# A change to a kernel

A Trainium2 kernel in raw Bass. Each change is traced through the code before it is run; then its result is given, and at the end why.

## The inputs

From the reference program:

~~~python
D_MODEL = 1024
BATCH = 1
SEQ = 256
DEPTH = 1
DEC_BATCH = 8
DEC_SEQ = 1
PAST_LEN = 2048
PAGE_SIZE = 128
GDN_HEADS = 8
GDN_DK = 128
GDN_DV = 128
QK_DIM = GDN_HEADS * GDN_DK
V_DIM = GDN_HEADS * GDN_DV
QKV_CH = 2 * QK_DIM + V_DIM
SHORT_CONV = 4
CHUNK = 64
CONF_CH = D_MODEL // 2
CONF_K = 31
N_EXPERTS = 32
TOP_K = 4
D_FF = D_MODEL
SWIGLU_LIMIT = 7.0
SWIGLU_ALPHA = 1.702
PLE_DIM = 256
NORM_EPS = 1e-6
LN_EPS = 1e-5
OFF_Q = 0
OFF_K = OFF_Q + QK_DIM
OFF_V = OFF_K + QK_DIM
OFF_Z = OFF_V + V_DIM
OFF_BETA = OFF_Z + V_DIM
OFF_A = OFF_BETA + GDN_HEADS
OFF_GLU = OFF_A + GDN_HEADS
OFF_GATE = OFF_GLU + 2 * CONF_CH
IN_COLS = OFF_GATE + 2 * D_MODEL
kernel_name = "hybrid_gdn_conformer_moe_step"
~~~

The reference program's inputs, by name, type and shape:

~~~text
x_prompt: float32 [1, 256, 1024]
x_sample: float32 [8, 1, 1024]
p_prompt: float32 [1, 1, 256, 256]
p_sample: float32 [1, 8, 1, 256]
state_gdn: float32 [1, 8, 8, 128, 128]
state_qkv_conv: float32 [1, 8, 3, 3072]
state_conf_conv: float32 [1, 8, 30, 512]
norm_mix: float32 [1, 1024]
w_in: float32 [1, 1024, 7184]
conv_qkv_w: float32 [1, 4, 3072]
a_log: float32 [1, 8]
dt_bias: float32 [1, 8]
gdn_norm: float32 [1, 128]
w_gdn_out: float32 [1, 1024, 1024]
conf_dw_w: float32 [1, 31, 512]
conf_dw_b: float32 [1, 512]
conf_ln_g: float32 [1, 512]
conf_ln_b: float32 [1, 512]
w_conf_out: float32 [1, 512, 1024]
w_out: float32 [1, 1024, 1024]
norm_ffn: float32 [1, 1024]
w_router: float32 [1, 1024, 32]
b_router: float32 [1, 32]
w_gate_up: float32 [1, 32, 1024, 2048]
b_gate_up: float32 [1, 32, 2048]
w_down: float32 [1, 32, 1024, 1024]
b_down: float32 [1, 32, 1024]
norm_ple: float32 [1, 1024]
w_ple_gate: float32 [1, 1024, 1024]
w_ple_proj: float32 [1, 256, 1024]
norm_final: float32 [1024]
~~~

## The kernel

This version passes the check below. Parts that the changes do not touch are left out, as marked.

~~~python
import concourse.bass as bass
from concourse import mybir
from contextlib import ExitStack
FP32 = mybir.dt.float32
FP32R = mybir.dt.float32r
INT32 = mybir.dt.int32
ALU = mybir.AluOpType
ACT = mybir.ActivationFunctionType
AX = mybir.AxisListType
P = 128
D = 1024
KD = D // P
TP, TS = 256, 8
T = TP + TS
H = 8
# ... lines 16 to 81 left out
BLOCK_OF = {(what, i): n for n, (what, i, _) in enumerate(BLOCKS)}
# ... lines 83 to 94 left out
BLOCKS32 = [(slice(0, 32), slice(32, 64)), (slice(64, 96), slice(96, 128))]
# ... lines 96 to 98 left out
EARLY = {(0, 0): ["par1"], (0, 1): ["par2", "par0"], (1, 0): ["ba"], (1, 2): ["hist0"], (2, 0): ["sp"], (2, 1): ["hist1"],
         (2, 2): ["ln"], (3, 0): ["x00", "x01"], (3, 1): ["gT"], (3, 2): ["gbt"], (4, 0): ["x10", "x11"], (4, 1): ["gct"],
# ... lines 101 to 111 left out
def _timetable():
    out = []
    for n in range(N_BLOCKS + 1):
        for third in range(3):
            out.append(("block", n, third))
            out += [("early", name, 0) for name in EARLY.get((n, third), [])]
            for g, start in enumerate(GDN_STARTS):
# ... lines 119 to 133 left out
SEMAPHORES = """consts x_loaded params_loaded ba_loaded late_loaded bd_loaded rows_loaded squares rstd_ready
 gain_loaded wr_loaded xroot xn_act xn_dve
 act_order dve_order pool_order conv_ready silu_sig qkv_ready sample_acc sample_sig u_ready z_sig
 gates_in b_high bias_ready e1_ready sp_in ln_ready expa gT_ready esc_in gcF_ready nsq nrm dec_diff
# ... lines 138 to 146 left out
        self.engine, self.sems, self.own = engine, sems, own
        self.count = {}
    def __call__(self, instruction, name=None):
# ... lines 150 to 153 left out
def build(nc, a, out):
    with ExitStack() as ctx:
        def sbuf(name, shape, dt=FP32):
            return ctx.enter_context(nc.sbuf_tensor(name, shape, dt))
        s = {n: ctx.enter_context(nc.semaphore(n)) for n in SEMAPHORES}
        first = {n: ctx.enter_context(nc.semaphore("e_" + n)) for n in EXPERT_SEMAPHORES}
        more = {n: ctx.enter_context(nc.semaphore("m_" + n)) for n in EXPERT_SEMAPHORES}
# ... lines 161 to 181 left out
        at = 24 * T
# ... lines 183 to 197 left out
        zT = carve(big, 0, H, T)
# ... lines 199 to 206 left out
        outputs = sbuf("outputs", [P, (H + 5) * T])
        oT = carve(outputs, 0, H, T)
# ... lines 209 to 214 left out
        aT = carve(lent, CONF + CB * T + 24 * (TS * HIST + 11), KD, T)
        bias = moe[0:2 * NE, 0:2 * D]
        x_slots = carve(lent, 2 * D, KD, SLOTS)
        hT = carve(lent, 2 * D + KD * SLOTS, KD, SLOTS)
        up = carve(conf, 0, CB, 286)
        us = carve(conf, CB * 286, CB, TS, CK)
        conf_sq = carve(conf, 0, CB, T)
        w_ple = carve(lent, 2 * D + 2 * KD * SLOTS, 2, D)
        pieces = carve(outputs, H * T, 5, T)
        raw = pieces[:, 0, :]
        acc = pieces[:, 1, :]
        sig = pieces[:, 2, :]
        xg = oT
        lq, sq_sum, sq_last = pieces[:, 0, :], pieces[:, 1, :], pieces[:, 2, :]
        sq = [pieces[:, 3, :], pieces[:, 4, :]]
        b_down = carve(outputs, H * T, D)[0:NE]
        vals = [pieces[:, 3, :], pieces[:, 4, :]]
        acc_odd = sbuf("acc_odd", [P, TP])
        accs = [acc[:, 0:TP], acc_odd[:]]
        sacc = sbuf("sacc", [P, 6, TS])
        stmp = sbuf("stmp", [P, 6, TS])
        hist_w = sbuf("hist_w", [P, 6, TS, HIST])
        par = sbuf("par", [P, 45])
        wconv = sbuf("wconv", [P, 4, 24])
        wdw = sbuf("wdw", [P, CK, CB])
        ident = sbuf("ident", [P, P])
        ones = sbuf("ones", [P, P])
# ... lines 242 to 248 stand in the diff
        order = sbuf("order", [1, NE], INT32)
# ... lines 250 to 257 stand in the diff
        gct = sbuf("gct", [P, 4, H])
        esc = sbuf("esc", [P, 4, H])
        eg = sbuf("eg", [P, 2, T])
        beta_s = sbuf("beta_s", [P, 2, TS])
        qk_s = sbuf("qk_s", [P, 2, TS])
        sv = sbuf("sv", [P, 2, TS])
        ostd = sbuf("ostd", [P, 2, T])
        st = sbuf("st", [P, 2, TS, P])
        krow = sbuf("krow", [P, P])
        vbd = sbuf("vbd", [P, 4, P])
        k_wide, w_wide, u_wide = sbuf("k_wide", [P, 4, 32]), sbuf("w_wide", [P, 4, 4, 33]), sbuf("u_wide", [P, 4, 4, 9])
        sfin = sbuf("sfin", [P, 2, P])
        qrow = sbuf("qrow", [CK - 1, 4 * P])
        pT = sbuf("pT", [P, 2, T])
        wr = sbuf("wr", [P, KD, NE])
        wba = vbd[:].rearrange("p r v -> p (r v)")[:, 0:KD * (32 + H)].rearrange("p (k c) -> p k c", k=KD)
        gain_mix = sbuf("gain_mix", [P, KD])
        x_sum = sbuf("x_sum", [P, 4])
        x_rstd = sbuf("x_rstd", [P, 4])
        brt = sbuf("brt", [TB, NE])
        eps = sbuf("eps", [P, 2])
        flag = sbuf("flag", [1, 1], INT32)
        slots = st[:].rearrange("p a b c -> p (a b c)")
        at = [0]
        def small(*shape):
            v = carve(slots, at[0], *shape)
            n = 1
            for x in shape:
# ... lines 286 to 302 left out
        before = small(TB)[0:TB]
# ... lines 304 to 314 left out
        bank = [ctx.enter_context(nc.psum_tensor(f"bank{i}", [P, 512], FP32)) for i in range(8)]
# ... lines 316 to 322 left out
        for names in EARLY.values():
            for name in names:
                early += {"gct": ["gct", "gcf"], "sp": [], "ln": [], "gT": [], "esc": []}.get(name, [name])
        for i, n in enumerate(early):
# ... lines 327 to 362 left out
        for i, b in enumerate((1, 5, 6, 7, 1, 0, 1, 0)):
# ... lines 364 to 373 left out
        def fill_done(name, instruction):
            instruction.then_inc(filled[uses[name][0]], 1)
# ... lines 376 to 390 left out
        for n, (kind, i) in enumerate(stream):
# ... lines 392 to 415 left out
        def _(sp):
            def load(dst, src, name):
                sp.dma_start(dst, src).then_inc(s[name], 16)
# ... lines 419 to 427 left out
            def load_rows():
                for o, c in ((0, OFF_BETA), (32, OFF_A)):
                    load(wba[:, :, o:o + H], w_in[:, c:c + H].rearrange("(k p) c -> p k c", p=P), "ba_loaded")
# ... lines 431 to 437 left out
            def load_rest():
                load(wr[:], a["w_router"][0].rearrange("(k p) c -> p k c", p=P), "wr_loaded")
                load(brt[:], a["b_router"][0:1, :].broadcast_to([TB, NE]), "wr_loaded")
# ... lines 441 to 447 left out
            def load_chunk(e, c, slot, sems):
                if c < KD:
                    dst, src = ring[:, slot, :], w_gu[e, c * P:(c + 1) * P, :]
                else:
                    r = 2 * P * (c - KD)
                    dst = ring[:, slot, :].rearrange("p (k d) -> p k d", k=2)
                    src = w_dn[e, r:r + 2 * P, :].rearrange("(p k) d -> p k d", k=2)
                sp.dma_start(dst, src).then_inc(sems[slot], 16)
# ... lines 456 to 463 left out
            for n, (kind, i) in enumerate(stream):
# ... lines 465 to 467 left out
                if kind == "in":
                    src = cols(w_in, i)
                elif kind == "conf":
                    src = cols(a["w_conf_out"][0], 512 * i, 512)
                elif kind == "gdn":
                    src = cols(a["w_gdn_out"][0], 256 * i)
                else:
                    src = cols(a["w_out"][0], 256 * i)
                sp.dma_start(chunk_view(kind, slot), src).then_inc(loaded[slot], 16)
                if n in between:
                    between[n]()
                if n == EXPERTS_EARLY:
                    wait_drained(sp, "o.3")
                    wait_drained(sp, "s2.3")
                    wait_drained(sp, f"ob.{H // 2 - 1}")
                    sp.wait_ge(s["kbg_ready"], H)
# ... lines 484 to 513 left out
            for t in range(NTB):
                for h in range(2):
                    wait_drained(sp, f"y{t}{h}")
                    side = slice(512 * h, 512 * (h + 1))
                    lo, hi = t * TB, min((t + 1) * TB, TP)
                    sp.dma_start(out[0][0, lo:hi, side], hm_tok[0:hi - lo, t, side]).then_inc(s["outs"], 16)
                    if t == NTB - 1:
                        sp.dma_start(out[1].rearrange("b s d -> (b s) d")[:, side],
                                     hm_tok[TP - lo:TB, t, side]).then_inc(s["outs"], 16)
# ... lines 523 to 528 left out
        def chunk(v, c):
            return v[:, c * CHUNK:(c + 1) * CHUNK]
        @block.tensor
        def _(pe):
            mm, tr = nc.tensor.matmul, nc.tensor.transpose
            pe.wait_ge(s["consts"], 2)
# ... lines 535 to 538 left out
            fill_done("gain", tr(b[:, 0:KD], stage[0:KD, 3, :], ident[0:KD, 0:KD]))
            def x_transposes(name, src, t, h):
                w = P if t < 2 else TS
                b = to_fill(pe, name)
                for i in range(4):
                    k = 4 * h + i
                    last = tr(b[:, i * w:(i + 1) * w], src[0:w, t, k * P:(k + 1) * P], ident[0:w, 0:w])
# ... lines 546 to 557 left out
            def early_step(name):
                if name[:3] == "par":
                    pe.wait_ge(s["params_loaded"], 16 * PARAM_DMAS)
                    i = int(name[3])
                    rows = (45, 96, 124)[i]
                    b = to_fill(pe, name)
                    fill_done(name, tr(b[:, 0:rows], stage[0:rows, i, :], ident[0:rows, 0:rows]))
                elif name[0] == "x":
                    x_transposes(name, xs, int(name[1]), int(name[2]))
                elif name[:4] == "hist":
                    pe.wait_ge(s["rows_loaded"], 16 * ROW_DMAS)
                    b = to_fill(pe, name)
                    for m in range(12):
                        kind, h = QKV_ORDER[12 * int(name[4]) + m]
                        c0 = kind * D + h * P
                        last = tr(b[:, m * R:(m + 1) * R], hist_rows[:, c0:c0 + P], ident[0:R, 0:R])
                    fill_done(name, last)
                elif name[:2] == "ch":
                    b = to_fill(pe, name)
                    for m in range(CB):
                        last = tr(b[:, m * 120:(m + 1) * 120], conf_rows[0:120, int(name[2]), m * P:(m + 1) * P],
                                  ident[0:120, 0:120])
                    fill_done(name, last)
                elif name == "pT":
                    b = to_fill(pe, name)
                    for t in range(2):
                        for k in range(2):
                            last = tr(b[:, k * TP + t * P:k * TP + (t + 1) * P], ps_tok[:, t, k * P:(k + 1) * P], ident[:])
                    fill_done(name, last)
                elif name == "pTs":
                    b = to_fill(pe, name)
                    for k in range(2):
                        last = tr(b[:, k * TS:(k + 1) * TS], ps_tok[0:TS, 2, k * P:(k + 1) * P], ident[0:TS, 0:TS])
                    fill_done(name, last)
                elif name == "ba":
                    pe.wait_ge(s["ba_loaded"], 16 * 2)
                    pe.wait_ge(s["consts"], CONSTS)
                    b = to_fill(pe, name)
                    for k in range(KD):
                        last = mm(b[0:32 + H, 0:T], wba[:, k, :], aT[:, k, :], start=k == 0, stop=k == KD - 1)
                    fill_done(name, last)
                elif name == "gbt":
# ... lines 600 to 607 stand in the diff
                    b = to_fill(pe, "gct")
                    for i in range(4):
                        last = mm(b[:, i * H:(i + 1) * H], (causal if i < 2 else ones)[:], gbt[:, i % 2, :], start=True, stop=True)
                    fill_done("gct", last)
                    b = to_fill(pe, "gcf")
                    for c in range(2):
                        last = mm(b[0:H, c * CHUNK:(c + 1) * CHUNK], gbt[:, c, :], causal[:], start=True, stop=True)
                    fill_done("gcf", last)
            def products4(name, lhs, rhs):
                b = to_fill(pe, name)
                for i in range(4):
                    last = mm(b[:, i * P:(i + 1) * P], lhs(i), rhs(i), start=True, stop=True)
                fill_done(name, last)
            def transposes4(name, src):
                b = to_fill(pe, name)
                for i in range(4):
                    last = tr(b[:, i * P:(i + 1) * P], src(i), ident[:])
                fill_done(name, last)
            def gdn_step(g, step):
                def name(x):
                    return f"{x}.{g}"
                AT, Dm, DT, M, QKT, kd, vb, dec, kb, kbg, qg, S1, nsq, nstd = work[g % 2]
                vn, osq = M, kb
                if step in SAMPLE_STEPS:
                    sample_step(g, *SAMPLE_STEPS[step])
                elif step == "norm":
                    pe.wait_ge(s["nsq"], g + 1)
                    for i in range(4):
                        b = to_fill(pe, name(f"n{i}"))
                        fill_done(name(f"n{i}"), mm(b[:, 0:T], ones[:], nsq[:, i, :], start=True, stop=True))
                elif step == "bcast":
                    pe.wait_ge(s["gcF_ready"], 1)
# ... lines 640 to 648 stand in the diff
                    products4(name("AT"), lambda i: chunk(k_of(g, i // 2), i % 2), lambda i: chunk(kb[:, i // 2, :], i % 2))
                    products4(name("QK"), lambda i: chunk(k_of(g, i // 2), i % 2), lambda i: chunk(q_of(g, i // 2), i % 2))
                elif step == "tokens":
                    transposes4(name("kt"), lambda i: chunk(k_of(g, i // 2), i % 2))
                    transposes4(name("vt"), lambda i: chunk(v_of(g, i // 2), i % 2))
                elif step == "t1":
                    pe.wait_ge(s["DT0_ready"], g + 1)
                    transposes4(name("T1"), lambda i: DT[:, i, :])
                elif step == "ad4":
                    wait_drained(pe, name("dm3"))
                    b = to_fill(pe, name(step))
                    for i in range(4):
                        for r, e in BLOCKS32:
                            last = mm(b[e, 32 * i:32 * (i + 1)], AT[r, i, e], Dm[r, i, r], start=True, stop=True)
                    fill_done(name(step), last)
                elif step == "dm4":
                    wait_drained(pe, name("ad4"))
                    wait_drained(pe, name("tr3"))
                    b = to_fill(pe, name(step))
                    for i in range(4):
                        for r, e in BLOCKS32:
                            last = mm(b[e, 32 * i:32 * (i + 1)], DT[e, i, e], M[e, i, 0:32], start=True, stop=True)
                    fill_done(name(step), last)
                elif step == "dt4":
                    b = to_fill(pe, name(step))
                    for i in range(4):
                        for r, e in BLOCKS32:
                            last = mm(b[r, 32 * i:32 * (i + 1)], M[e, i, 0:32], DT[e, i, e], start=True, stop=True)
# ... lines 677 to 695 left out
                elif step[:2] == "dm":
                    lv = int(step[2])
                    wait_drained(pe, name(f"ad{lv}"))
                    if lv:
                        wait_drained(pe, name(f"tr{lv - 1}"))
                    products4(name(step), lambda i: DT[:, i, :], lambda i: M[:, i, :])
                elif step[:2] == "tr":
# ... lines 703 to 722 left out
                elif step == "ks":
# ... lines 724 to 726 left out
                    for j in range(2):
                        last = mm(b[:, j * P:(j + 1) * P], chunk(kbg[:, j, :], 1), S1[:, j, :], start=True, stop=True)
                    fill_done(name(step), last)
                elif step == "o":
                    wait_drained(pe, name("QK"))
                    b = to_fill(pe, name(step))
                    for j in range(2):
                        o = 2 * j * P
                        mm(b[:, o:o + P], vn[:, 2 * j, :], QKT[:, 2 * j, :], start=True, stop=True)
                        mm(b[:, o + P:o + 2 * P], S1[:, j, :], chunk(qg[:, j, :], 1), start=True, stop=False)
# ... lines 737 to 743 left out
            def sample_step(g, step, j):
                h = 2 * g + j
                if step == "kap":
# ... lines 747 to 749 left out
                    fill_done(f"kap.{g}", tr(b[:, P:2 * P], k_wide[:].rearrange("p q i -> p (q i)"), ident[:]))
                elif step == "skq":
# ... lines 752 to 756 left out
                    for r in range(4):
                        cols = slice(r * P, (r + 1) * P)
# ... lines 759 to 761 left out
                        for q in range(4):
                            last = mm(b[32 * q:32 * q + 8, cols], u[:, q, 8 * r:8 * (r + 1)], ident[:], start=False, stop=True)
                    fill_done(f"skq.{g}", last)
                elif step == "ob":
                    wait_drained(pe, f"skq.{g}")
                    b = to_fill(pe, f"ob.{g}")
                    own = ident[:].rearrange("p (q c) -> p q c", c=32)[:, :, 4:8]
# ... lines 769 to 771 left out
                elif step == "kv":
                    wait_drained(pe, f"kap.{g}")
                    wait_drained(pe, f"skq.{g}")
                    for i in range(2):
                        b = to_fill(pe, f"kv{i}.{h}")
                        rows = slice(32 * (2 * j + i), 32 * (2 * j + i) + 4)
                        fill_done(f"kv{i}.{h}", mm(b[:], krow[rows, :], vbd[rows, :, :].rearrange("b i v -> b (i v)"),
                                                   start=True, stop=True))
            for kind, n, x in TIMETABLE:
# ... lines 781 to 800 left out
                elif kind == "conf_rows":
                    pe.wait_ge(s["u_ready"], 8)
                    bb = to_fill(pe, f"crow{n}")
                    for i in range(CB):
                        if n == 0:
                            last = tr(bb[0:30, i * P:(i + 1) * P], up[:, i, 256:286], ident[:])
                        else:
                            last = tr(bb[0:TS, i * P:(i + 1) * P], us[:, i, :, CK - 1], ident[:])
                    fill_done(f"crow{n}", last)
                elif kind == "tail":
# ... lines 811 to 813 left out
                    for i in range(4):
                        m = QKV_ORDER.index(divmod(4 * n + i, H))
                        last = tr(bb[0:11, i * P:(i + 1) * P], tail[:, m, :], ident[:])
# ... lines 817 to 840 left out
            dense("ba", "gdn", 2, H, lambda k: oT[:, k, :])
            pe.wait_ge(s["mix"], KD)
            def tokens_of(k):
                pe.wait_ge(s["xg_ready"], k + 1)
                for j in range(NTB):
                    name = f"hm{2 * j + k // 4}"
                    b = to_fill(pe, name) if k % 4 == 0 else bank[uses[name][0]][:]
                    x = tr(b[0:TB, (k % 4) * P:(k % 4 + 1) * P], xg[:, k, j * TB:(j + 1) * TB], ident[:])
# ... lines 849 to 853 left out
            def raw_logits(b, k):
                q = slice(NE * (k % 4), NE * (k % 4 + 1))
# ... lines 856 to 873 left out
            for j in range(NTB):
                cols_j = slice(j * TB, (j + 1) * TB)
# ... lines 876 to 884 left out
            pe.wait_ge(s["consts"], CONSTS + 2)
# ... lines 886 to 890 left out
            mm(b[0:TB, NE:3 * NE], ones[0:TB, 0:TB], sel[:, 0, :].unsqueeze(1).broadcast_to([TB, 2, NE]), start=False, stop=False)
# ... lines 892 to 922 left out
            def group(sm, sems, prefilled, n, kind, first, last_one, end=False, ple=False):
                at = n * PAIR_ROUNDS
                tiles = TILES[id(kind)]
                last_tiles = [max(i for i, tile in enumerate(tiles) if tile[0] == x) for x in range(2)]
# ... lines 927 to 934 left out
                for c in range(KD):
                    for x in range(2):
                        wait_loaded(sems, prefilled, at, 2 * c + x)
                    for t in range(4):
                        for i, (x, lo, hi) in enumerate(tiles):
# ... lines 940 to 956 left out
                for h in range(2):
                    pe.wait_ge(sm["hid"], n * 2 + h + 1)
                    for i in range(4):
                        k = 4 * h + i
                        rows_of = gbuf[:, 2 * P * (k // 2):2 * P * (k // 2 + 1)].rearrange("s (p two) -> s two p", two=2)
                        last = tr(bank[h][:, i * P:(i + 1) * P], rows_of[:, k % 2, :], ident[:])
# ... lines 963 to 971 left out
                for c in range(CHUNKS - KD):
# ... lines 973 to 976 left out
                    for k in range(2):
                        m = 2 * c + k
                        for t in range(2):
                            for i, (x, lo, hi) in enumerate(tiles):
# ... lines 981 to 989 left out
            def gated_by_slot(sm, n, first):
# ... lines 991 to 993 left out
                for j in range(NTB):
                    last = tr(bank[2][0:SLOTS, j * TB:(j + 1) * TB], gated[:, j, :], ident[0:TB, 0:TB])
# ... lines 996 to 1010 left out
            for j in range(NTB):
                last = tr(b[0:NE, j * TB:(j + 1) * TB], gates[:, j, :], ident[0:TB, 0:TB])
# ... lines 1013 to 1045 left out
            def final_tokens(k):
                pe.wait_ge(s["xg_ready"], 2 * KD + k + 1)
                for t in range(NTB):
                    name = f"y{t}{k // 4}"
                    b = to_fill(pe, name) if k % 4 == 0 else bank[uses[name][0]][:]
                    x = tr(b[0:TB, (k % 4) * P:(k % 4 + 1) * P], x3g[:, k, t * TB:(t + 1) * TB], ident[:])
# ... lines 1052 to 1072 left out
            for t in range(NTB):
                cols_t = slice(t * TB, (t + 1) * TB)
# ... lines 1075 to 1078 left out
        def _(act):
            tell = Teller(act, s, "act_order")
            A = nc.scalar.activation
            def out_of(instruction, name):
                instruction.then_inc(drain_sem(name), 1)
                wait_drained(act, name)
            def load(dst, src, name):
                act.dma_start(dst, src).then_inc(s[name], 16)
# ... lines 1087 to 1093 left out
            act.wait_ge(s["consts"], 1)
# ... lines 1095 to 1104 left out
            out_of(nc.scalar.copy(gain_mix[:], to_drain(act, "gain")[:, 0:KD]), "gain")
            for h in range(2):
                b = to_drain(act, f"xn0{h}")
                for i in range(4):
                    k = 4 * h + i
                    x = A(aT[:, k, 0:P], b[:, i * P:(i + 1) * P], ACT.Copy, scale=gain_mix[:, k:k + 1])
                out_of(x, f"xn0{h}")
            def early_step(name):
                if name == "par0":
                    out_of(nc.scalar.copy(par[:], to_drain(act, "par0")[:, 0:45]), "par0")
                elif name == "par1":
                    b = to_drain(act, "par1")
                    for t in range(4):
                        i = nc.scalar.copy(wconv[:, t, :].rearrange("p (g k j) -> p k g j", g=4, k=3),
                                           b[:, 24 * t:24 * (t + 1)].rearrange("p (k g j) -> p k g j", k=3, g=4))
                    out_of(i, "par1")
                elif name == "par2":
                    out_of(nc.scalar.copy(wdw[:].rearrange("p t b -> p (t b)"), to_drain(act, "par2")[:, 0:CK * CB]), "par2")
                elif name[0] == "x" and name[2] == "0":
                    t = int(name[1])
                    w = P if t < 2 else TS
                    b = to_drain(act, name)
                    out_of(nc.scalar.copy(xT[:, 0:4, t * P:t * P + w], b[:, 0:4 * w].rearrange("p (k t) -> p k t", k=4)), name)
                elif name == "pT":
                    b = to_drain(act, name)
                    out_of(nc.scalar.copy(pT[:, :, 0:TP], b[:].rearrange("p (k t) -> p k t", k=2)), name)
                elif name == "pTs":
                    b = to_drain(act, name)
# ... lines 1133 to 1139 stand in the diff
                    tell(A(small8[:, 2:3], small8[:, 0:1], ACT.Exp), "expa")
                    act.wait_ge(s["sp_in"], 1)
                    tell(A(tmp8b, tmp8b, ACT.Exp), "e1_ready")
                elif name == "ln":
                    act.wait_ge(s["gates_in"], 1)
                    tell(A(tmp8b, tmp8b, ACT.Ln), "ln_ready")
                elif name == "gbt":
                    out_of(nc.scalar.copy(gbt[:].rearrange("p i h -> p (i h)"), to_drain(act, "gbt")[:, 0:4 * H]), "gbt")
                elif name == "esc":
                    act.wait_ge(s["esc_in"], 1)
                    tell(A(esc[:], esc[:], ACT.Exp))
            def squares(dst, wait):
                for k in range(KD):
                    wait(k)
                    A(dst[:, k, :], xT[:, k, :], ACT.Square).then_inc(s["squares"], 1)
            def root(dst, name, scale, e=0):
                act.wait_ge(s["consts"], CONSTS)
                b = to_drain(act, name)
                out_of(A(dst, b[:, 0:T], ACT.Sqrt, bias=eps[:, e:e + 1], scale=scale), name)
            def log(dst, name, scale):
                b = to_drain(act, name)
                out_of(A(dst, b[:, 0:T], ACT.Ln, bias=eps[:, 0:1], scale=scale), name)
            def gdn_step(g, step):
                def name(x):
                    return f"{x}.{g}"
                AT, Dm, DT, M, QKT, kd, vb, dec, kb, kbg, qg, S1, nsq, nstd = work[g % 2]
                vn, osq = M, kb
                if g and step in ("nsq", "decay"):
# ... lines 1168 to 1180 left out
                elif step == "ob":
                    b = to_drain(act, f"ob.{g}")
                    out_of(nc.scalar.copy(oT[:, 2 * g:2 * g + 2, TP:T], b[:, 0:2 * TS].rearrange("p (j i) -> p j i", j=2)), f"ob.{g}")
                elif step in SCALE_STEPS:
                    wait_drained(act, f"skq.{g}")
                    j, i0 = divmod(4 * SCALE_STEPS.index(step), TS)
                    for i in range(i0, i0 + 4):
                        x = A(st[:, j, i, :], st[:, j, i, :], ACT.Copy, scale=eg[:, j, TP + i:TP + i + 1])
# ... lines 1189 to 1200 left out
                elif step == "decay":
# ... lines 1202 to 1204 left out
                    for j in range(2):
                        b = to_drain(act, name(f"bcg{j}"))
                        act.wait_ge(s["dec_diff"], 4 * g + 2 * j + 2)
                        out_of(A(eg[:, j, :], b[:, 0:T], ACT.Exp), name(f"bcg{j}"))
# ... lines 1209 to 1219 left out
                elif step in ("ad4", "dm4", "dt4"):
                    b = to_drain(act, name(step))
                    for r, e in BLOCKS32:
                        rows = r if step == "dt4" else e
                        x = b[rows, 0:P].rearrange("p (i c) -> p i c", i=4)
                        if step == "ad4":
                            x = A(M[rows, :, 0:32], x, ACT.Copy)
                        else:
                            x = A(Dm[rows, :, r] if step == "dm4" else DT[rows, :, e], x, ACT.Copy, scale=-1.0)
# ... lines 1229 to 1236 left out
                elif step[:2] == "tr":
# ... lines 1238 to 1245 left out
                elif step == "o":
                    b = to_drain(act, name(step))
                    out_of(nc.scalar.copy(oT[:, 2 * g:2 * g + 2, 0:TP], b[:].rearrange("p (j t) -> p j t", j=2)), name(step))
# ... lines 1249 to 1259 left out
            for kind, n, x in TIMETABLE:
                if kind == "block" and x == 0:
                    what, i = BLOCKS[n - 2][:2] if n >= 2 else (None, 0)
                    if what == "qkv":
                        act.wait_ge(s["conv_ready"], i + 1)
                        tell(A(sig[:, 0:TP], accs[i % 2], ACT.Sigmoid), "silu_sig")
                    what, i = BLOCKS[n - 3][:2] if n >= 3 else (None, 0)
                    if what == "qkv" and i % 6 == 5:
                        act.wait_ge(s["sample_acc"], i // 6 + 1)
                        tell(A(stmp[:], sacc[:], ACT.Sigmoid), "sample_sig")
# ... lines 1270 to 1274 left out
                    if what == "val":
                        if i >= 2:
                            act.wait_ge(s["u_ready"], 2 * (i - 1))
                        else:
                            act.wait_ge(s["gcF_ready"], 1)
                        out_of(nc.scalar.copy(vals[i % 2], b[:, 0:T]), name)
                    elif what == "sig":
                        if i:
                            act.wait_ge(s["u_ready"], 2 * i)
                        else:
                            act.wait_ge(s["gcF_ready"], 1)
                        out_of(A(rstd[:], b[:, 0:T], ACT.Sigmoid), name)
                    elif what == "qkv":
                        if i:
                            act.wait_ge(s["conv_ready"], i)
                        else:
                            act.wait_ge(s["consts"], CONSTS)
                        tell(nc.scalar.copy(raw[:, HIST:HIST + TP], b[:, 0:TP]))
# ... lines 1293 to 1296 left out
                        A(accs[i % 2], b[:, 0:TP], ACT.Copy, scale=wconv[:, HIST, i:i + 1])
                        out_of(nc.scalar.copy(tail[:, i, :], b[:, TP - HIST:T]), name)
                    elif what == "z":
# ... lines 1300 to 1303 left out
                        tell(A(rstd[:], b[:, 0:T], ACT.Sigmoid), "z_sig")
                    else:
                        dst = gaT if what == "ga" else gbT
                        out_of(A(dst[:, i, :], b[:, 0:T], ACT.Sigmoid), name)
# ... lines 1308 to 1311 left out
                elif kind in ("conf_rows", "tail"):
                    name = f"crow{n}" if kind == "conf_rows" else f"tail{n}"
                    rows = (30 if n == 0 else TS) if kind == "conf_rows" else 11
# ... lines 1315 to 1317 left out
                    out_of(nc.scalar.copy(qrow[0:rows, :], b[0:rows, :]), name)
# ... lines 1319 to 1331 left out
                elif kind == "conf" and n == "sig":
                    act.wait_ge(s["caff"], 1)
                    tell(A(conf_sq, cv[:], ACT.Sigmoid), "csig")
# ... lines 1335 to 1369 left out
            def group(sm, n, used, first, last_one, ple=False):
# ... lines 1371 to 1376 left out
                for h in range(2):
                    act.wait_ge(sm["gate_in"], n * 2 + h + 1)
                    A(gsig[:, 512 * h:512 * (h + 1)], gbuf[:, 512 * h:512 * (h + 1)], ACT.Sigmoid,
# ... lines 1380 to 1412 left out
            tell(A(small8[:, 3:4], small8[:, 0:1], ACT.Sigmoid))
            for i in range(KD):
                wait_drained(act, f"pg{i}")
                A(ple_gate[i % 2], ple_gate[i % 2], ACT.Sigmoid).then_inc(s["ple_sig"], 1)
# ... lines 1417 to 1434 left out
        def _(dve):
            v = nc.vector
            tell = Teller(dve, s, "dve_order")
            def out_of(instruction, name):
                instruction.then_inc(drain_sem(name), 1)
                wait_drained(dve, name)
# ... lines 1441 to 1452 left out
            for t in (1, 2):
                w = P if t < 2 else TS
                for h in range(2):
                    b = to_drain(dve, f"xn{t}{h}")
                    out_of(v.tensor_tensor(aT[:, 4 * h:4 * h + 4, t * P:t * P + w],
                                           b[:, 0:4 * w].rearrange("p (k t) -> p k t", k=4),
                                           gain_mix[:, 4 * h:4 * h + 4].unsqueeze(2).broadcast_to([P, 4, w]), ALU.mult), f"xn{t}{h}")
            def early_step(name):
                if name[0] == "x" and name[2] == "1":
                    t = int(name[1])
                    w = P if t < 2 else TS
                    b = to_drain(dve, name)
                    out_of(v.tensor_copy(xT[:, 4:8, t * P:t * P + w], b[:, 0:4 * w].rearrange("p (k t) -> p k t", k=4)), name)
                elif name[:4] == "hist":
                    i = int(name[4])
                    b = to_drain(dve, name)
                    out_of(v.tensor_copy(hist[:, 12 * i:12 * (i + 1), :].rearrange("p m r -> p (m r)"), b[:, 0:12 * TS * HIST]), name)
                elif name[:2] == "ch":
                    i = int(name[2])
                    b = to_drain(dve, name)
                    for m in range(CB):
                        c = v.tensor_copy(us[:, m, 4 * i:4 * i + 4, 0:CK - 1],
                                          b[:, 120 * m:120 * (m + 1)].rearrange("p (b t) -> p b t", b=4))
                    out_of(c, name)
                elif name == "sp":
                    wait_drained(dve, "ba")
                    dve.wait_ge(s["params_loaded"], 16 * PARAM_DMAS)
                    tell(v.tensor_scalar(tmp8, tmp8, small8[:, 1:2], None, ALU.add))
                    tell(v.tensor_scalar(tmp8b, tmp8, -1.0, None, ALU.mult))
                    tell(v.tensor_tensor(tmp8b, tmp8b, tmp8, ALU.min), "sp_in")
                elif name == "ln":
                    dve.wait_ge(s["e1_ready"], 1)
                    tell(v.tensor_scalar(tmp8b, tmp8b, 1.0, None, ALU.add), "gates_in")
                elif name == "gT":
                    dve.wait_ge(s["ln_ready"], 1)
# ... lines 1488 to 1501 stand in the diff
                return b[:].rearrange("p (i c) -> p i c", i=4)
            def each4(x):
                return x.unsqueeze(1).broadcast_to([P, 4, P])
            def gdn_step(g, step):
                def name(x):
                    return f"{x}.{g}"
                AT, Dm, DT, M, QKT, kd, vb, dec, kb, kbg, qg, S1, nsq, nstd = work[g % 2]
                vn, osq = M, kb
                q2, k2 = qkvT[:, 6 * g:6 * g + 2, :], qkvT[:, 6 * g + 2:6 * g + 4, :]
                if step in SAMPLE_STEPS:
                    sample_step(g, *SAMPLE_STEPS[step])
                elif step == "nrm":
                    if g >= 2:
                        wait_drained(dve, f"o.{g - 2}")
                    dve.wait_ge(s["inverse_norms"], g + 1)
                    tell(v.scalar_tensor_tensor(q2, q2, float(P) ** -0.5, nstd[:, 0:2, :], ALU.mult, ALU.mult), "nrm")
                    tell(v.tensor_tensor(k2, k2, nstd[:, 2:4, :], ALU.mult), "nrm")
                    for j in range(2):
                        b = to_drain(dve, name(f"bcb{j}"))
                        tell(v.tensor_tensor(kb[:, j, :], k_of(g, j), b[:, 0:T], ALU.mult), "kb_ready")
                        out_of(v.tensor_copy(beta_s[:, j, :], b[:, TP:T]), name(f"bcb{j}"))
                elif step == "decay":
                    for j in range(2):
                        h = 2 * g + j
                        b = to_drain(dve, name(f"bcg{j}"))
                        for c in range(2):
                            tell(v.tensor_scalar(dec[:, 2 * j + c, :], chunk(b, c), gct[:, c, h:h + 1], 0.0,
                                                 ALU.subtract, ALU.min), "dec_diff")
# ... lines 1530 to 1534 left out
                elif step == "scores":
                    b = to_drain(dve, name("AT"))
                    tell(v.tensor_tensor(four(DT), b[:], four(DT), ALU.mult))
                    tell(v.tensor_tensor(DT[:], DT[:], each4(ident[:]), ALU.add), "DT0_ready")
# ... lines 1539 to 1572 left out
            def sample_step(g, step, j):
                h = 2 * g + j
                kbg, qg = work[g % 2][9], work[g % 2][10]
                qs, ks, vs = (qkvT[:, 6 * g + 2 * i:6 * g + 2 * i + 2, TP:T] for i in range(3))
                kbgs, qgs = by_tile(kbg[:, :, TP:T]), by_tile(qg[:, :, TP:T])
# ... lines 1578 to 1598 left out
            def conv_taps(i, first_tap, end):
                wait_drained(dve, proj_of("qkv", i))
                x = accs[i % 2]
                for t in range(first_tap, end):
                    tell(v.scalar_tensor_tensor(x, raw[:, t:t + TP], wconv[:, t, i:i + 1], x, ALU.mult, ALU.add),
                         "conv_ready" if t == HIST - 1 else None)
            def sample_conv(g, part):
                b = slice(6 * g, 6 * g + 6)
                hh = hist[:, b, :].rearrange("p m (b t) -> p m b t", t=HIST)
                w = wconv[:, :, b]
                if part == "history":
                    w = w[:, 0:HIST, :].rearrange("p t m -> p m t").unsqueeze(2).broadcast_to([P, 6, TS, HIST])
                    tell(v.tensor_tensor(hist_w[:], hh, w, ALU.mult))
                    tell(v.tensor_reduce(sacc[:], hist_w[:], AX.X, ALU.add))
                else:
                    w = w[:, HIST, :].unsqueeze(2).broadcast_to([P, 6, TS])
                    tell(v.tensor_tensor(stmp[:], tail[:, b, HIST:11], w, ALU.mult))
                    tell(v.tensor_tensor(sacc[:], sacc[:], stmp[:], ALU.add), "sample_acc")
            def sample_taps(i):
                p = vals[0][:, 0:TS * CK].rearrange("p (b t) -> p b t", b=TS)
                tell(v.tensor_tensor(p, us[:, i, :, :], wdw[:, :, i].unsqueeze(1).broadcast_to([P, TS, CK]), ALU.mult))
                tell(v.tensor_reduce(cv[:, i, TP:T], p, AX.X, ALU.add))
                tell(v.tensor_scalar(cv[:, i, TP:T], cv[:, i, TP:T], par[:, 32 + i:33 + i], None, ALU.add),
                     "conf_done" if i == CB - 1 else None)
            def conf_taps(at, n):
                for t in range(at, min(at + n, CK * CB + CB)):
# ... lines 1625 to 1628 left out
                    x, w = cv[:, i, 0:TP], wdw[:, tap, i:i + 1]
                    if tap == 0:
                        tell(v.tensor_scalar(x, up[:, i, 0:TP], w, par[:, 32 + i:33 + i], ALU.mult, ALU.add))
                    else:
                        tell(v.scalar_tensor_tensor(x, up[:, i, tap:tap + TP], w, x, ALU.mult, ALU.add))
            def over_blocks(x):
                return x.unsqueeze(1).broadcast_to([P, CB, T])
            for kind, n, x in TIMETABLE:
                if kind == "block" and n:
# ... lines 1638 to 1641 left out
                    if x == 0 and what == "sig":
                        wait_drained(dve, name)
                        wait_drained(dve, proj_of("val", i))
                        if i == 0:
                            dve.wait_ge(s["consts"], CONSTS)
                        tell(v.tensor_tensor(up[:, i, 30:286], vals[i % 2][:, 0:TP], rstd[:, 0:TP], ALU.mult), "u_ready")
                        tell(v.tensor_tensor(us[:, i, :, CK - 1], vals[i % 2][:, TP:T], rstd[:, TP:T], ALU.mult), "u_ready")
# ... lines 1649 to 1651 left out
                    if x == 1 and before == "qkv":
                        dve.wait_ge(s["silu_sig"], j + 1)
                        tell(v.tensor_tensor(qkvT[:, j, 0:TP], accs[j % 2], sig[:, 0:TP], ALU.mult), "qkv_ready")
                    if x == 1 and earlier == "qkv" and m % 6 == 5:
                        dve.wait_ge(s["sample_sig"], m // 6 + 1)
                        tell(v.tensor_tensor(qkvT[:, m - 5:m + 1, TP:T], sacc[:], stmp[:], ALU.mult), "sample_ready")
# ... lines 1658 to 1703 left out
            for i in range(KD):
# ... lines 1705 to 1714 left out
                if i == 3:
                    dve.wait_ge(s["b_high"], 1)
                    low_rows = slice(NE, 2 * NE)
# ... lines 1718 to 1742 left out
            dve.wait_ge(s["consts"], CONSTS + 2)
# ... lines 1744 to 1746 left out
            def sides(kind, pos):
                at = 0
                for x, cap in kind:
                    yield pos + x, slice(at, at + cap), cap
                    at += cap
            def make_selector(sm, eye, kind, pos):
                for at, side, cap in sides(kind, pos):
                    x = v.tensor_copy(selector[:, side], eye[:, bass.ds(at, 1)].broadcast_to([2 * NE, cap]))
                x.then_inc(sm["selector"], 1)
            def make_onehot(sm, n, kind, pos, low=0):
                for at, side, cap in sides(kind, pos):
                    x = v.tensor_tensor(onehot[:, :, side],
                                        iota[:, bass.ds(low, cap)].unsqueeze(1).broadcast_to([TB, NTB, cap]),
                                        rank[:, :, bass.ds(at, 1)].broadcast_to([TB, NTB, cap]), ALU.is_equal)
                x.then_inc(sm["onehot"], 1)
                dve.wait_ge(sm["onehot"], n + 1)
            def make_gated(sm, kind, pos):
                for at, side, cap in sides(kind, pos):
                    x = v.tensor_tensor(gated[:, :, side], onehot[:, :, side],
                                        gates[:, :, bass.ds(at, 1)].broadcast_to([TB, NTB, cap]), ALU.mult)
# ... lines 1767 to 1817 left out
            tell(v.tensor_tensor(gates[:], gates[:], wsum[:].unsqueeze(2).broadcast_to([TB, NTB, NE]), ALU.mult), "gates")
            wait_drained(dve, "gTr")
            left = NE - FREE
            def each_row(x):
                return x[:, FREE:].unsqueeze(1).broadcast_to([TB, ROWS, left])
            placed = FULL_AT + SLIM_AT
            for i, pos in enumerate(placed):
# ... lines 1825 to 1833 left out
                tell(v.tensor_tensor(moved[:, :, FREE:], table[:, :, pos:pos + 1].broadcast_to([TB, ROWS, left]),
# ... lines 1835 to 1854 left out
            with dve.If(most > CAP):
                dve.wait_ge(first["sc_added"], GROUPS * KD)
                for i, pos in enumerate(FULL_AT):
# ... lines 1858 to 1866 left out
                for i, pos in enumerate(SLIM_AT):
# ... lines 1868 to 1885 left out
            for i in range(KD):
                b = to_drain(dve, f"pg{i}")
                x = ple_gate[i % 2]
                out_of(v.tensor_tensor(x, b[:, 0:T], rstd[:], ALU.mult), f"pg{i}")
                if i >= 2:
                    dve.wait_ge(s["squares3"], i)
                    tell(v.tensor_tensor(sum3, sum3, sq3[(i - 1) % 2], ALU.add), "squares" if i == KD - 1 else None)
                dve.wait_ge(s["ple_sig"], i + 1)
                tell(v.tensor_tensor(x, x, pp[i], ALU.mult))
                tell(v.tensor_tensor(xT[:, i, :], xT[:, i, :], x, ALU.add), "x3")
                if i == KD - 1:
                    dve.wait_ge(s["xg_ready"], 3 * KD - 1)
                    tell(v.tensor_scalar(x3g[:, i, :], xT[:, i, :], par[:, 24 + i:25 + i], None, ALU.mult), "xg_ready")
            wait_drained(dve, "ss3")
            tell(v.reciprocal(rstd_t, root_t), "rstd_ready")
            for t in range(NTB):
                b = to_drain(dve, f"y{t}1")
                out_of(v.tensor_scalar(hm_tok[0:TB, t, 512:D], b[0:TB, :], rstd_t[:, t:t + 1], None, ALU.mult), f"y{t}1")
        @block.gpsimd
        def _(pool):
            g_ = nc.gpsimd
            tell = Teller(pool, s, "pool_order")
            tell(g_.memset(ident[:], 0.0))
            tell(g_.affine_select(out=ident[:], in_=ident[:], compare_op=ALU.not_equal, fill=1.0, base=0,
                                  pattern=[[-1, P]], channel_multiplier=1))
            tell(g_.memset(eps[:, 0:1], NORM_EPS))
            tell(g_.memset(eps[:, 1:2], LN_EPS), "consts")
            tell(g_.memset(ones[:], 1.0), "consts")
# ... lines 1914 to 1920 stand in the diff
            tell(g_.memset(k_wide[:], 0.0))
            tell(g_.memset(w_wide[:], 0.0))
            tell(g_.memset(u_wide[:], 0.0))
            tell(g_.memset(raw[:, 0:HIST], 0.0))
            tell(g_.memset(up[:, :, 0:CK - 1], 0.0), "consts")
            tell(g_.memset(neg_first[:], 0.0))
            x = neg_first[:].rearrange("p (a b) -> p a b", b=2)[:, :, 1]
            tell(g_.affine_select(out=x, in_=x, compare_op=ALU.not_equal, fill=-1.0, base=0,
                                  pattern=[[-2, P // 2]], channel_multiplier=1))
            tell(g_.memset(neg_mask[:], 0.0))
            for lv, side in enumerate(LEVELS):
                n = P // (2 * side)
                x = neg_mask[:, lv, :].rearrange("p (a b i) -> p a b i", a=n, b=2)[:, :, 0, :]
                tell(g_.memset(x, -1.0))
                tell(g_.affine_select(out=x, in_=x, compare_op=ALU.is_ge, fill=0.0, base=-side,
                                      pattern=[[-2 * side, n], [0, side]], channel_multiplier=1))
                tell(g_.affine_select(out=x, in_=x, compare_op=ALU.is_ge, fill=0.0, base=2 * side - 1,
                                      pattern=[[2 * side, n], [0, side]], channel_multiplier=-1),
                     "masks_ready" if lv == len(LEVELS) - 1 else None)
            def gdn_step(g, step):
                AT, Dm, DT, M, QKT, kd, vb, dec, kb, kbg, qg, S1, nsq, nstd = work[g % 2]
                vn, osq = M, kb
                if step == "nrm":
                    pool.wait_ge(s["kb_ready"], 2 * (g + 1))
                    for j in range(2):
                        wait_drained(pool, f"bcg{j}.{g}")
                    tell(g_.tensor_tensor(kbg[:], kb[:], eg[:], ALU.mult), "kbg_ready")
                    tell(g_.tensor_tensor(qg[:], qkvT[:, 6 * g:6 * g + 2, :], eg[:], ALU.mult), "kbg_ready")
# ... lines 1949 to 1953 left out
            tell(g_.iota(iota_int[:, 0:NE], pattern=[[1, NE]], base=0, channel_multiplier=0))
            tell(g_.tensor_copy(expert_row, iota_int[:, 0:NE]))
            tell(g_.iota(iota_int, pattern=[[1, NO_RANKS + CAP]], base=int(FAR), channel_multiplier=0))
            tell(g_.tensor_copy(iota, iota_int))
            for i in range(2):
                r = slice(NE * i, NE * (i + 1))
                tell(g_.iota(iota_int[r, 0:1], pattern=[[0, 1]], base=0, channel_multiplier=1))
                tell(g_.tensor_copy(expert_of[r, :], iota_int[r, 0:1]), "consts" if i else None)
            tell(g_.affine_select(out=before, in_=ones[0:TB, 0:TB], compare_op=ALU.is_ge, fill=0.0, base=-1,
                                  pattern=[[1, TB]], channel_multiplier=-1), "consts")
# ... lines 1964 to 1967 left out
_OUTS = [(1, TP, D), (TS, 1, D), (1, 1, H, P, P), (1, 1, HIST, QKV), (1, 1, CK - 1, CC),
         (1, TS, H, P, P), (1, TS, HIST, QKV), (1, TS, CK - 1, CC)]
def kernel(**inputs):
# ... lines 1971 to 1979 left out
    for i, shape in enumerate(_OUTS):
# ... lines 1981 to 1984 left out
~~~

## The check

Each version is built for the chip and then run in the instruction-level simulator with its race detector on. The run must end, and the outputs must be finite and agree with the reference within bounds. A version can fail by a data race, a semaphore race, a deadlock, NaN or inf, wrong values, a read of memory that it has not written, or a refusal by the build. The simulator fills memory that was never written with NaN and refuses most reads of bytes that still belong to an earlier tile.

## Change 1, to the kernel above

~~~diff
--- before.py
+++ after.py
@@ -242,7 +242,7 @@
         causal = sbuf("causal", [P, P])
         neg_first = sbuf("neg_first", [P, P])
         neg_mask = sbuf("neg_mask", [P, len(LEVELS) + 1, P])
-        sel8 = sbuf("sel8", [H, H, P])
+        sel8 = sbuf("sel8", [P, H, P])
         eye4 = sbuf("eye4", [P, NE])
         eye2 = eye4[0:2 * NE, :]
         eye_order = sbuf("eye_order", [2 * NE, NE])
@@ -250,8 +250,9 @@
         expert_of = sbuf("expert_of", [TB, 1])
         selector = sbuf("selector", [2 * NE, SLOTS], FP32R)
         rstd = sbuf("rstd", [P, T])
-        rows8 = sbuf("rows8", [H, 2, T])
-        betaT, gcF = rows8[:, 0, :], rows8[:, 1, :]
+        rows4 = sbuf("rows4", [P, T])
+        gcF = [rows4[q:q + H, :] for q in (0, 64)]
+        betaT = [rows4[q:q + H, :] for q in (32, 96)]
         gT, tmp8, tmp8b = rstd[0:H], vals[0][0:H], vals[1][0:H]
         small8 = sbuf("small8", [H, 4])
         gbt = sbuf("gbt", [P, 4, H])
@@ -600,8 +601,8 @@
                     pe.wait_ge(s["gT_ready"], 1)
                     wait_drained(pe, "ba")
                     b = to_fill(pe, "gbt")
-                    for i, src in enumerate((gT, gT, betaT, betaT)):
-                        last = tr(b[:, i * H:(i + 1) * H], chunk(src, i % 2), ident[0:H, 0:H])
+                    for i, (src, rows) in enumerate(2 * [(gT, slice(0, H))] + 2 * [(betaT[0], slice(32, 32 + H))]):
+                        last = tr(b[:, i * H:(i + 1) * H], chunk(src, i % 2), ident[rows, rows])
                     fill_done("gbt", last)
                 elif name == "gct":
                     wait_drained(pe, "gbt")
@@ -640,9 +641,9 @@
                     wait_drained(pe, "gcf")
                     wait_drained(pe, "ba")
                     for j in range(2):
-                        for x, src in (("bcg", gcF), ("bcb", betaT)):
+                        for x, src, row in (("bcg", gcF[j], 64 * j), ("bcb", betaT[j], 64 * j + 32)):
                             b = to_fill(pe, name(f"{x}{j}"))
-                            fill_done(name(f"{x}{j}"), mm(b[:, 0:T], sel8[:, 2 * g + j, :], src, start=True, stop=True))
+                            fill_done(name(f"{x}{j}"), mm(b[:, 0:T], sel8[row:row + H, 2 * g + j, :], src, start=True, stop=True))
                 elif step == "scores":
                     pe.wait_ge(s["nrm"], 2 * (g + 1))
                     pe.wait_ge(s["kb_ready"], 2 * (g + 1))
@@ -1133,7 +1134,8 @@
                     out_of(nc.scalar.copy(pT[:, :, TP:T], b[:, 0:2 * TS].rearrange("p (k t) -> p k t", k=2)), name)
                 elif name == "ba":
                     b = to_drain(act, name)
-                    tell(A(betaT, b[0:H, 0:T], ACT.Sigmoid))
+                    for x in betaT:
+                        tell(A(x, b[0:H, 0:T], ACT.Sigmoid))
                     out_of(nc.scalar.copy(tmp8, b[32:32 + H, 0:T]), name)
                 elif name == "sp":
                     act.wait_ge(s["params_loaded"], 16 * PARAM_DMAS)
@@ -1488,14 +1490,16 @@
                     tell(v.scalar_tensor_tensor(tmp8, tmp8, 0.0, tmp8b, ALU.max, ALU.add))
                     dve.wait_ge(s["expa"], 1)
                     tell(v.tensor_scalar(gT, tmp8, small8[:, 2:3], -1.0, ALU.mult, ALU.mult), "gT_ready")
-                    tell(v.tensor_copy(gcF[:, TP:T], gT[:, TP:T]), "gcF_ready")
+                    tell(v.tensor_copy(gcF[0][:, TP:T], gT[:, TP:T]))
+                    tell(v.tensor_copy(gcF[1][:, TP:T], gT[:, TP:T]), "gcF_ready")
                 elif name == "gct":
                     b = to_drain(dve, "gct")
                     out_of(v.tensor_copy(gct[:].rearrange("p i h -> p (i h)"), b[:, 0:4 * H]), "gct")
                     tell(v.tensor_tensor(esc[:, 0:2, :], gct[:, 2:4, :], gct[:, 0:2, :], ALU.subtract))
                     tell(v.tensor_copy(esc[:, 2:4, :], gct[:, 2:4, :]), "esc_in")
                     b = to_drain(dve, "gcf")
-                    out_of(v.tensor_copy(gcF[:, 0:TP], b[0:H, 0:TP]), "gcf")
+                    tell(v.tensor_copy(gcF[0][:, 0:TP], b[0:H, 0:TP]))
+                    out_of(v.tensor_copy(gcF[1][:, 0:TP], b[0:H, 0:TP]), "gcf")
             def four(x):
                 return x[:].rearrange("p i c -> p (i c)")
             def bank4(b):
@@ -1914,7 +1918,9 @@
             tell(g_.memset(wba[:, :, H:32], 0.0))
             tell(g_.affine_select(out=causal[:], in_=ones[:], compare_op=ALU.is_ge, fill=0.0, base=0,
                                   pattern=[[1, P]], channel_multiplier=-1))
-            tell(g_.tensor_copy(sel8[:], ident[0:H, 0:H].unsqueeze(2).broadcast_to([H, H, P])), "consts")
+            for q in range(4):
+                r = slice(32 * q, 32 * q + H)
+                tell(g_.tensor_copy(sel8[r, :, :], ident[r, r].unsqueeze(2).broadcast_to([H, H, P])), "consts" if q == 3 else None)
             for i in range(4):
                 r = slice(NE * i, NE * (i + 1))
                 tell(g_.tensor_copy(eye4[r, :], ident[r, r]))
~~~

### Trace

1. The hunks, in order.
 - `sel8` goes from `[H, H, P]` to `[P, H, P]`.
 - `rows8` `[H, 2, T]` becomes `rows4` `[P, T]`. `gcF` is now two views (rows 0–7 and 64–71) and `betaT` two views (rows 32–39 and 96–103).
 - TensorE `gbt`: the last two transposes read `betaT[0]` and `ident[32:40, 32:40]`, into the same bank `b`.
 - TensorE `bcast`: operands at rows 0, 32, 64 and 96.
 - ScalarE `ba`: two Sigmoids instead of one.
 - VectorE `gT` and `gct`: two copies each into `gcF`; `gcF_ready` and the `gcf` drain sit on the second.
 - GpSimd: four copies fill `sel8`; `consts` rises at `q == 3`.

2. Space. Per partition, `sel8` is 8·128·4 = 4096 bytes before and after, because the partition count does not alter the per-partition size. `rows8` was 2·264·4 = 2112 bytes and `rows4` is 264·4 = 1056. The kernel shrinks, so space closes.

3. Who writes `sel8`? `r = slice(32 * q, 32 * q + H)` gives rows 0–7, 32–39, 64–71 and 96–103. Each copy takes `ident[r, r]`, an 8×8 diagonal block and hence an identity, broadcast over 128 columns. For q = 2, row 64+m holds ones at `[m, :]` and zeros elsewhere. `bcast` reads `sel8[row:row+H, ...]` with `row` 0, 32, 64 or 96, exactly the written rows. `consts` still rises once here, so its total does not move. The "ba" step on TensorE waits for `CONSTS` before any later `bcast`. GpSimd input and output share partitions and lie in SBUF. The read of unwritten rows 8–31 that would have been a worry does not occur.

4. Does every row of `rows4` have a writer before its reader? `ba` runs `for x in betaT: tell(A(x, b[0:H, 0:T], ACT.Sigmoid))`, filling rows 32–39 and 96–103 over all 264 columns. Then `out_of(... tmp8 ..., "ba")` raises the drain. TensorE waits `wait_drained(pe, "ba")` before both `gbt` and `bcast`. The body of `Teller.__call__` is left out; ScalarE is in any case strict FIFO by the Trainium skill's PSUM page, and the instruction that raises the drain comes last. PSUM rows 0–7 to SBUF rows 32 and 96 is a shift of start partition, as in the retained `b[32:32 + H]` to rows 0–7.

5. `gcF`. The columns `TP:T` = 256–263 of both views come from the two VectorE copies of `gT`, the second raising `gcF_ready` to 1. `pe.wait_ge(s["gcF_ready"], 1)` therefore follows both. Columns 0–255 come from two copies of `b[0:H, 0:TP]`; the drain sits on the second, and `wait_drained(pe, "gcf")` precedes the matmuls. ScalarE waiters on `gcF_ready >= 1` (`val`, `sig`) need VectorE's last readers of `tmp8` and `tmp8b` (in `vals`) and of `gT` (in `rstd`); the increment moves only one instruction later. The counts of `gcF_ready` and of the `gcf` drain do not change, so neither deadlock nor semaphore ambiguity appears on them.

6. `bcast` by hand, g = 0: j = 0 issues `bcg0` from row 0 and `bcb0` from row 32; j = 1 issues `bcg1` from row 64 and `bcb1` from row 96. Stationary and moving operands start at the same partition, a legal 32-row tile position, with K = 8. Values: `sel8[64:72, 1, :]` against `gcF[1]` selects row 64+1, head 1, as wanted; `g` = 3, j = 1 selects head 7. Can two of these row tiles write one bank together? Each calls `to_fill` for its own name, so each output is a separate bank fill and any reuse passes through a drain. That closes it as far as the printed lines show; the body of `to_fill` is left out.

7. `gbt` by hand. `b = to_fill(pe, "gbt")` is called once. Then:
 - i = 0: `gT` rows 0–7, columns 0–127, into `b[:, 0:8]`.
 - i = 1: `gT` rows 0–7, columns 128–255, into `b[:, 8:16]`.
 - i = 2: `betaT[0]` rows 32–39, into `b[:, 16:24]`.
 - i = 3: the same rows, into `b[:, 24:32]`.

 The values are right: `ident[32:40, 32:40]` is an identity and both operands start at 32. The layout `beta` at columns 2H and 3H of `gbt` is unchanged.

8. Is trip 1 ordered against trip 2 in that bank? Before the change all four transposes used rows 0–7, hence one row tile. Now trip 1 is in the row tile at 0 and trip 2 in the row tile at 32. No wait, drain or semaphore stands between them; `fill_done("gbt", last)` comes only on trip 3. The Trainium skill's PSUM page says different row tiles cannot access one PSUM bank at the same time, that software must synchronise them, and that measured cases with one bank and quadrant raise a collision at four or more fp32 columns per matmul. Here each writes 8 fp32 columns over 128 partitions, hence all four quadrants of the same bank. Its TensorE page says matmuls in distinct row groups run concurrently, starting about 4 ns apart; start and completion in program order therefore does not stop their writes from overlapping.

9. Does the retained code already mix row tiles in one bank and quadrant? `ad4` reads row tiles 0 and 64 but writes `b[32:64]` and `b[96:128]`, distinct quadrants. `dt4` reads rows 32 and 96 and writes quadrants 0–31 and 64–95. `kv` takes a new `to_fill` per row tile. None of these printed lines has the pattern of step 8, so they offer no cover for it. What the simulator's detector does with two TensorE writers is not shown.

10. Weighing. Values, space, counts, start partitions and first writes all close. The one open place is the `gbt` bank, where two row tiles write the same bank and quadrants with nothing between them, on every schedule. The forecast is a PSUM bank conflict at trips 1 and 2 of `gbt`; the remaining doubt is whether the check tracks conflicts inside TensorE.

Verdict before the run: it fails with a data race (chance of passing: 42 in 100).

### Result

The version failed with a data race.

~~~text
PsumBankConflict: PSUM bank conflict (core 0): PE WRITE(bank5) and the earlier PE WRITE(bank5) both use PSUM bank 5, partitions 0-31, and nothing orders them: the earlier instruction is PE instruction #118 and engine PE is only synchronized with PE instructions through #111. PSUM collision: two Tensor Engine matmuls from different row tiles (stationary operands at SBUF partitions 0 and 32, tiling mode 32x128) write the same PSUM bank quadrant (partitions 0-127 and 0-127) without ordering. The PE array runs different row tiles of one tiling mode concurrently; on trn2 this is NRT error 1004 (PSUM_COLLISION) at 4 or more fp32 columns per matmul and silently wrong sums at 1-2 columns.
Prior Instruction I-1312 :  PE Matmult out=[dt.float32@bank5_set+8:[[512, 128], [1, 8]]] in=[dt.float32@ident_set:[[128, 8], [1, 8]], dt.float32@rstd_set+128:[[264, 8], [1, 128]]] start_tensor_calc=True stop_tensor_calc=True is_transpose=True tile_size=(32, 128) tile_position=(0, 0) 
Current Instruction I-1313 :  PE Matmult out=[dt.float32@bank5_set+16:[[512, 128], [1, 8]]] in=[dt.float32@ident_set+4128:[[128, 8], [1, 8]], dt.float32@rows4_set+8448:[[264, 8], [1, 128]]] start_tensor_calc=True stop_tensor_calc=True is_transpose=True tile_size=(32, 128) tile_position=(32, 0) 
~~~

## Trying a fix

Step 8 found it: I-1312 reads `gT` at partition 0 and I-1313 `betaT[0]` at 32, both writing `bank5`. A repair must give all four transposes one row tile; swapping the `gcF` and `betaT` quadrants does so without a new semaphore, keeping `bcast` spread.

~~~diff
--- before.py
+++ after.py
@@ -252,6 +252,6 @@
         rstd = sbuf("rstd", [P, T])
         rows4 = sbuf("rows4", [P, T])
-        gcF = [rows4[q:q + H, :] for q in (0, 64)]
-        betaT = [rows4[q:q + H, :] for q in (32, 96)]
+        gcF = [rows4[q:q + H, :] for q in (32, 96)]
+        betaT = [rows4[q:q + H, :] for q in (0, 64)]
         gT, tmp8, tmp8b = rstd[0:H], vals[0][0:H], vals[1][0:H]
         small8 = sbuf("small8", [H, 4])
@@ -602,5 +602,5 @@
                     wait_drained(pe, "ba")
                     b = to_fill(pe, "gbt")
-                    for i, (src, rows) in enumerate(2 * [(gT, slice(0, H))] + 2 * [(betaT[0], slice(32, 32 + H))]):
+                    for i, (src, rows) in enumerate(2 * [(gT, slice(0, H))] + 2 * [(betaT[0], slice(0, H))]):
                         last = tr(b[:, i * H:(i + 1) * H], chunk(src, i % 2), ident[rows, rows])
                     fill_done("gbt", last)
@@ -642,5 +642,5 @@
                     wait_drained(pe, "ba")
                     for j in range(2):
-                        for x, src, row in (("bcg", gcF[j], 64 * j), ("bcb", betaT[j], 64 * j + 32)):
+                        for x, src, row in (("bcg", gcF[j], 64 * j + 32), ("bcb", betaT[j], 64 * j)):
                             b = to_fill(pe, name(f"{x}{j}"))
                             fill_done(name(f"{x}{j}"), mm(b[:, 0:T], sel8[row:row + H, 2 * g + j, :], src, start=True, stop=True))
~~~

`gT`, `betaT[0]` and `ident[0:H, 0:H]` now all start at partition 0, so the four `gbt` transposes share a row tile. `bcast` still uses rows 0, 32, 64 and 96, and `sel8` holds an identity selector at each. Space, counts and waits stay as they are. The remaining risk is a second conflict among the `bcast` matmuls if left-out `to_fill` does not order a bank's reuse, or a left-out reader; both look unlikely. Chance of passing: 87 in 100.

The patched version passed the check.

The run confirms that one row tile for the four `gbt` transposes cures the fault with no added wait. One row tile is not the only possible repair, as the try's "must" says: a wait for the second transpose to complete before the third, or a separate bank for the `betaT` transposes, would also keep the two row tiles apart. The swap of the `gcF` and `betaT` quadrants gives up no part of the change: `bcast` still reads rows 0, 32, 64 and 96. The pass shows that the check found no conflict in `bcast`, where the forecast named the left-out `to_fill` as its risk; the patched version was not run on a chip.

## Why change 1 failed

The deciding rule is in the Trainium skill's PSUM page: different row tiles of one tiling mode must not write one bank and quadrant unordered. Before the change `betaT` stood at rows 0–7 like `gT`, so the four transposes shared one row tile and queue order was enough. A chip would likely be harmed too, since the page measured error 1004 at four or more columns per matmul; this kernel was not run on one.

The trace in hindsight. The forecast was right, and step 8 decided it. The steps that hold include 2, 3, 7 and 8; recounted were the 4096, 2112 and 1056 bytes, the `sel8` rows, the 8 columns per transpose, and the quadrants of `ad4` and `dt4`.

The first result settles the doubt in steps 9 and 10: the check does track two writers inside TensorE. Step 6 rested on the left-out body of `to_fill`, and step 4 named that of `Teller.__call__`. The patched version still alternates row tiles in `bcast`, one `to_fill` each, and the check accepted it. A simulator pass settles nothing about the chip there.

To carry over. When a change moves a TensorE operand to another start partition, list every matmul and transpose that fills the same PSUM bank and quadrant, and check that those of one tiling mode keep one row tile or have a wait or an explicit drain between them.
